# A change to a kernel

A Trainium2 kernel in raw Bass. Each change is traced through the code before it is run; then its result is given, and at the end why.

## The inputs

From the reference program:

~~~python
D_MODEL = 2048
BATCH = 1
SEQ = 256
DEPTH = 1
DEC_BATCH = 8
DEC_SEQ = 4
PAST_LEN = 2048
PAGE_SIZE = 128
MIX_A = D_MODEL // 2
MIX_B = D_MODEL - MIX_A
A_HEAD = 64
A_HEADS = MIX_A // A_HEAD
A_DECAY_RANK = 64
A_ICL_RANK = 64
A_GATE_RANK = 128
A_GN_EPS = A_HEAD * 1e-5
B_HEADS = 4
B_DV = MIX_B // B_HEADS
B_DQK = B_DV // 2
B_CONV = 4
B_CHUNK = 64
PEER_HEADS = 8
PEER_NKEYS = 128
PEER_NEXP = PEER_NKEYS * PEER_NKEYS
PEER_DKEY = 256
PEER_TOPK = 16
PEER_BLOCK = 128
NORM_EPS = 1e-6
A_SHIFT_COLS = 3 * MIX_A + A_DECAY_RANK + A_ICL_RANK + A_GATE_RANK
B_QK_COLS = 2 * B_HEADS * B_DQK
B_REST_COLS = 2 * MIX_B + 2 * B_HEADS
N_IN = A_SHIFT_COLS + B_QK_COLS + B_REST_COLS
A_SPLITS = (MIX_A, 2 * MIX_A, 3 * MIX_A, 3 * MIX_A + A_DECAY_RANK, 3 * MIX_A + A_DECAY_RANK + A_ICL_RANK)
B_SPLITS = (MIX_B, 2 * MIX_B, 2 * MIX_B + B_HEADS)
kernel_name = 'hybrid_rwkv7_mlstm_peer_step'
~~~

The reference program's inputs, by name, type and shape:

~~~text
x_prompt: float32 [1, 256, 2048]
x_sample: float32 [8, 4, 2048]
c_prompt: float32 [1, 2048]
c_sample: float32 [8, 2048]
state_rwkv_shift: float32 [1, 8, 3328]
state_rwkv_wkv: float32 [1, 8, 16, 64, 64]
state_mlstm_conv: float32 [1, 8, 3, 1024]
state_mlstm_C: float32 [1, 8, 4, 128, 256]
state_mlstm_n: float32 [1, 8, 4, 128]
state_mlstm_m: float32 [1, 8, 4]
w_ada: float32 [1, 2048, 12288]
b_ada: float32 [1, 12288]
norm_mix_g: float32 [1, 2048]
w_in: float32 [1, 2048, 6408]
a_mu: float32 [1, 3328]
a_w0: float32 [1, 1024]
a_w2: float32 [1, 64, 1024]
a_a0: float32 [1, 1024]
a_a2: float32 [1, 64, 1024]
a_g2: float32 [1, 128, 1024]
a_kk: float32 [1, 1024]
a_ka: float32 [1, 1024]
a_rk: float32 [1, 16, 64]
a_lnw: float32 [1, 1024]
a_lnb: float32 [1, 1024]
b_conv_w: float32 [1, 4, 1024]
b_conv_b: float32 [1, 1024]
b_ig_bias: float32 [1, 4]
b_fg_bias: float32 [1, 4]
b_norm_g: float32 [1, 1024]
w_out: float32 [1, 2048, 2048]
norm_ffn_g: float32 [1, 2048]
peer_wq: float32 [1, 2048, 2048]
peer_keys: float32 [1, 2, 8, 128, 128]
peer_u: float32 [1, 16384, 2048]
peer_v: float32 [1, 16384, 2048]
w_ada_final: float32 [2048, 4096]
b_ada_final: float32 [4096]
norm_final_g: float32 [2048]
~~~

## The kernel

This version passes the check below. Parts that the changes do not touch are left out, as marked.

~~~python
import math
from contextlib import ExitStack
import numpy as np
import concourse.bass as bass
from concourse import mybir
F32 = mybir.dt.float32
F32R = mybir.dt.float32r
U32 = mybir.dt.uint32
ALU = mybir.AluOpType
ACT = mybir.ActivationFunctionType
AX = mybir.AxisListType
P = 128
D = 2048
KT = D // P
TP, NB, TS = 256, 8, 4
SM = NB * TS
N = TP + SM
NS = NB + 1
MIX = D // 2
MT = MIX // P
AH, AHD = 16, 64
# ... lines 22 to 25 left out
L = 64
# ... lines 27 to 29 left out
PH, NK, TOPK = 8, 128, 16
# ... lines 31 to 42 left out
PRM, PRM_N = columns([
# ... lines 44 to 47 left out
RING_SLOTS = 4
# ... lines 49 to 54 left out
M_SILC = M_CST1 + (CST1_N + 7) // 8 * 8
AUX, AUX_N = columns([("n0", NB * BH), ("m0", NB), ("conv", MT * NB * 3), ("shift", AT * NB), ("wg", KT * 36),
                      ("w2", MIX), ("a2", MIX), ("g2", MIX)])
M_AUX = M_SILC + KT * 32
M_ADAS = M_AUX + (AUX_N + 7) // 8 * 8
M_YMIX = M_ADAS + D
M_H = M_YMIX + KT * N
M_Q = M_H + KT * N
QUARTER = NK // 4
# ... lines 64 to 66 left out
M_ACTS = M_H2HI + KT * N
M_VACT = M_ACTS + 2 * QUARTER * N
M_PICKT = M_VACT + 8 * N
M_X1 = 45200
# ... lines 71 to 80 left out
def constants():
# ... lines 82 to 118 left out
    comp = np.zeros((P, 38))
# ... lines 120 to 133 left out
    def link(self, ins):
        self.n = self.n + 1
        ins.then_inc(self.sem, 1)
        self.eng.wait_ge(self.sem, self.n)
def build(nc, T):
    ctx = ExitStack()
    with ctx:
        kept = ctx.enter_context(nc.sbuf_tensor("kept", [P, M_BASE], F32))
        staged = ctx.enter_context(nc.sbuf_tensor("staged", [P, ARENA - M_BASE], F32))
        ps = [ctx.enter_context(nc.psum_tensor(f"bank{i}", [P, 512], F32)) for i in range(8)]
        sems = {}
        def S(name):
            if name not in sems:
                sems[name] = ctx.enter_context(nc.semaphore(name))
            return sems[name]
        def words(at, *dims, rows=P, first=0):
            mem, at = (kept, at) if at < M_BASE else (staged, at - M_BASE)
            v = mem[first:first + rows, at:at + math.prod(dims)]
            if len(dims) > 1:
                names = "abcd"[:len(dims)]
                v = v.rearrange(f"p ({' '.join(names)}) -> p {' '.join(names)}", **dict(zip(names[1:], dims[1:])))
            return v
        def cst0(name, rows=P):
            return words(M_CST0 + CST0[name][0], CST0[name][1], rows=rows)
        def cst1(name, *dims, rows=P):
            return words(M_CST1 + CST1[name][0], *(dims or (CST1[name][1],)), rows=rows)
        def prm(name, i=None, n=1, rows=P, first=0):
            at, size = PRM[name]
            return words(M_PRM + at + (i or 0), n if i is not None else size, rows=rows, first=first)
        def aux(name, *dims, rows=P):
            return words(M_AUX + AUX[name][0], *(dims or (AUX[name][1],)), rows=rows)
# ... lines 165 to 168 left out
        blk = cst1("blk")
# ... lines 170 to 175 left out
        ymix = words(M_YMIX, KT, N)
# ... lines 177 to 232 left out
        low = words(za + 2 * MT * N, 2, N)
        ar = words(M_Q, MT, 2, N)
        b0 = M_Q + 2 * MT * N
# ... lines 236 to 244 left out
        headed = words(M_AUX, N, rows=64, first=64)
# ... lines 246 to 248 left out
        m2 = m1 + 5 * AH * L
# ... lines 250 to 264 left out
        tn = words(M_AUX + AUX["wg"][0], 2, N)
        hrt = words(m2, 2, N)
# ... lines 267 to 272 left out
        assert s0 + 1024 <= m2
        vm, SAm = words(m2, 4, NB, AHD), words(m2 + 2 * HW, 4, NB, AHD)
        G_s = words(M_AUX + AUX["a2"][0], 2, 2, 2, 2 * SM)
        Ti_s, Tt_s, X_s, mk_s = (words(M_AUX + AUX["a2"][0] + 4 * HS + e * HS, 4, SM) for e in range(4))
        SA_s = words(M_AUX + AUX["w2"][0], 4, AHD)
# ... lines 278 to 291 stand in the diff
        sc = words(m4, 3, GR, NK)
        rest = words(m4 + 3 * GR * NK, GR, NK)
        eq = words(m4 + 3 * GR * NK, PH * TOPK, TOPK)
        assert 4 * GR * NK <= QUARTER * N
# ... lines 296 to 319 left out
        def parts(name, at, *dims):
            t = nc.alloc_sbuf_tensor_at(name, [P, math.prod(dims)], F32R, offset=base + 4 * at)[:, :]
            if len(dims) > 1:
                names = "abcd"[:len(dims)]
                t = t.rearrange(f"p ({' '.join(names)}) -> p {' '.join(names)}", **dict(zip(names[1:], dims[1:])))
            return t
        ring_lo = parts("ring_lo", M_RING, RING_SLOTS, D)
        hi_front = [parts("hi_front0", q5, D), parts("hi_front1", M_ADAS, D)]
        hi_peer = parts("hi_peer", M_HI2, 2, D)
        h_hi, h_lo = parts("h_hi", q5 + D, KT, N), parts("h_lo", M_H, KT, N)
        assert q5 + D + KT * N <= za
        early = [words(q5 + D + KT * N + b * D, D) for b in range(2)]
        assert (q5 + D + KT * N) % 8 == 0 and q5 + D + KT * N + 2 * D <= za + MT * N
# ... lines 333 to 338 stand in the diff
            names = " ".join("xyz"[:len(v.shape) - 2])
            return v[..., TP:N].rearrange(f"p {names} (b t) -> p {names} b t", t=TS)
        ADA_TILES, Z_TILES = KT, 2 * AT - 2
        n_ada0 = 0
        n_z = n_ada0 + 2 * ADA_TILES
        n_ada1 = n_z + 50
        n_wo = n_ada1 + 4 * ADA_TILES
        n_q = n_wo + KT
# ... lines 347 to 351 left out
        used = S("weights_used")
        def arrived(eng, n, i=0):
            eng.wait_ge(landed[n % RING_SLOTS], (i + (n // RING_SLOTS + 1)) * 16)
        def dense_index(n):
            return n - n_z if n < n_ada1 else n - n_wo + 50
        def acts_split_n(n):
# ... lines 358 to 367 stand in the diff
        XN_ORDER = [0, 1, 3, 2] + [kt for b in range(5, KT, 2) for kt in (b, b - 1)]
        HI_ORDER = [0, 1, 2, 4] + [kt for b in range(3, KT - 3, 2) for kt in (b, b + 3)] + [13, 15]
# ... lines 370 to 374 left out
        HEAD_ORDER = (0, 4, 1, 5, 2, 6, 3, 7)
        def head_bank(f):
            return 2 * (f // 4) + f % 2
        def head_rows(f, n=8):
            return slice(64 + 32 * (f // 4), 64 + 32 * (f // 4) + n)
# ... lines 380 to 396 left out
        def ada_bank(j, quarter):
            return ps[4 + quarter] if j < 2 else ps[6 + quarter % 2]
        def turn_bank(j):
            return ps[1] if j < 2 else ps[7]
        def parts_turned(j):
# ... lines 402 to 408 stand in the diff
        def _(sp):
            def load(n, src, i=0, wait=True):
                if wait:
                    sp.wait_ge(used, i * RING_SLOTS + (n - RING_SLOTS + 1))
                sp.dma_start(ring[n % RING_SLOTS], src).then_inc(landed[n % RING_SLOTS], 16)
            def ada(j):
                part = ada_order[j]
                w, at = (T["w_ada"], part * D) if part < 6 else (T["w_adaf"], (part - 6) * D)
                for b in range(4):
                    for q in range(4):
                        n = ada_tile(j, b) + q
                        src = w[q * 512:(q + 1) * 512, at + b * 512:at + (b + 1) * 512]
                        if n >= RING_SLOTS:
                            sp.wait_ge(used, n - RING_SLOTS + 1)
                        sp.dma_start(ring[n % RING_SLOTS].rearrange("p (k c) -> p k c", k=4),
                                     src.rearrange("(k p) c -> p k c", p=P)).then_inc(landed[n % RING_SLOTS], 16)
# ... lines 425 to 435 left out
            def load_early(q, body, i=0):
                at = G_A * D + body * 512
                cols = slice(at, at + 512) if isinstance(i, int) else bass.ds(i * 512 + at, 512)
# ... lines 439 to 459 left out
            with sp.Fori(0, 5) as i:
                load_body(4, AT + 4, 0, i=i)
            with sp.Fori(0, 2) as i:
                load_body(24, 0, 5, i=i)
            load_body(32, 8, 7, last=True)
# ... lines 465 to 471 stand in the diff
            v_dram = T["peer_v"].rearrange("(a b) d -> b a d", b=NK)
            for s, (what, q) in enumerate(segments):
# ... lines 474 to 486 left out
                else:
                    for half in range(2):
                        with sp.Fori(0, SEG // 16) as i:
                            for j in range(8):
# ... lines 491 to 493 left out
                                sp.wait_ge(used, i * 8 + (n - RING_SLOTS + 1))
                                sp.dma_start(ring[n % RING_SLOTS].rearrange("p (b d) -> p b d", b=2),
                                             src.rearrange("b a d -> a b d")).then_inc(landed[n % RING_SLOTS], 16)
# ... lines 497 to 505 left out
        def _(pool):
# ... lines 507 to 514 left out
            def lo(n, i=0):
                for c in range(2):
                    cols = slice(c * D // 2, (c + 1) * D // 2)
                    pool.wait_ge(S("hi_ready"), i * 8 + (2 * dense_index(n) + c + 1))
                    pool.tensor_tensor(ring_lo[:, n % RING_SLOTS, cols], ring[n % RING_SLOTS][:, cols],
                                       hi_slot(n)[:, cols].bitcast(F32), ALU.subtract).then_inc(S("lo_ready"), 1)
            def lo_tiles(n, count):
                with pool.Fori(0, count // RING_SLOTS) as i:
                    for j in range(RING_SLOTS):
                        lo(n + j, i)
# ... lines 525 to 545 left out
            for p in range(PAIRS):
# ... lines 547 to 562 left out
                if p == 0:
                    pool.wait_ge(S("rk_made"), 2)
                    pool.tensor_tensor(k, k, over(prm("rk"), 2, N), ALU.mult).then_inc(S("rk_ready"), 1)
# ... lines 566 to 572 left out
            pool.tensor_tensor(vm, over(vtok_s2, 2, NB), over(over(cst1("seq"), 1, 4), 3, AHD), ALU.mult).then_inc(S("vm_ready"), 1)
            pool.wait_ge(S("state_step"), CH)
            pool.dma_start(T["wkv_p"], state).then_inc(S("wkv_stored"), 16)
# ... lines 576 to 581 stand in the diff
            def pool_low(kt):
# ... lines 583 to 589 stand in the diff
                pool.wait_ge(S("xn_ready"), xn_made(kt))
                pool.tensor_scalar(h2_kt, h2_kt, mods[:, SH_C, kt, 0:1], None, ALU.add).then_inc(S("pool_shift"), 1)
# ... lines 592 to 604 left out
        def _(pe):
            def matmul(out, lhsT, rhs, start=True, stop=True):
                return pe.matmul(out, lhsT, rhs, start=start, stop=stop)
            def turn(out, in_):
                return pe.transpose(out, in_, ident[0:in_.shape[0], 0:in_.shape[0]])
            def norm_sum(sq, first, bank, parts, step=0):
                for kt in range(parts):
                    if kt == 0 or step:
                        pe.wait_ge(S("squares"), first + kt * step)
                    mm = matmul(ps[bank][:, 0:N], ones, sq[:, kt, :], kt == 0, kt == parts - 1)
# ... lines 615 to 621 stand in the diff
                mm.then_inc(S("ada_turned"), 1)
            def ada_step(j, quarter, q):
# ... lines 624 to 630 stand in the diff
                arrived(pe, n)
                for i in range(4):
                    for g in range(4):
                        mm = matmul(out[32 * g:32 * g + 32, 0:P], silc[:, 4 * q + i, :],
# ... lines 635 to 646 stand in the diff
                    pe.wait_ge(S("ada_copied"), i + 8)
                for k_ in range(4):
# ... lines 649 to 653 left out
            def early_turn(i):
                pe.wait_ge(S("ada_copied"), i + 9)
                matmul(ps[7][:, bass.ds(i * (4 * NS), 4 * NS)], early_row, cst1("fold")).then_inc(S("ada_turned"), 1)
# ... lines 657 to 660 left out
            def dense(n, hi, lo, i, bank, split=None, middle=None):
                w_hi, w_lo = hi_slot(n), ring_lo[:, n % RING_SLOTS]
                for kt in range(KT):
                    if kt == 8 and middle is not None:
                        early_step(i, middle)
                    if kt % 8 == 0:
                        pe.wait_ge(S("lo_ready"), i * 8 + (2 * dense_index(n) + kt // 8 + 1))
                    if split == "h2":
# ... lines 669 to 679 stand in the diff
                w = P if b < 2 else SM
                for q in range(3):
# ... lines 682 to 694 left out
            def gate_part(b):
                pe.wait_ge(S("act_split"), SPLIT_BASE["h"] + 5 * (b + 1))
# ... lines 697 to 708 left out
            gate_part(3).then_inc(S("gates_ready"), 1)
            pe.wait_ge(S("mods_raw"), 1)
            with pe.Fori(0, EARLY_BODIES) as i:
                for j in range(4):
                    pe.wait_ge(S("z_free"), i * 4 + (j + 1))
                    dense(n_z + j, h_hi, h_lo, i, j % 2, "h", {0: 0, 2: 3}.get(j))
# ... lines 715 to 724 stand in the diff
            pe.wait_ge(S("exp_done"), 2)
            for u in range(2 * BH):
# ... lines 727 to 733 left out
            pe.wait_ge(S("z_free"), 52)
# ... lines 735 to 770 left out
            for h in range(BH):
# ... lines 772 to 810 left out
                matmul(ps[4][:, DV + 1:DV + 1 + NB], ktok_s[0:SM, h, :], cst1("seq", rows=SM)).then_inc(S("upd_ready"), 1)
# ... lines 812 to 815 left out
            for f in range(MT):
                for q, w in enumerate((aux("w2"), aux("a2"))):
                    if f >= 2:
                        pe.wait_ge(S("low_used"), 2 * (f - 2) + q + 1)
                    matmul(ps[2 * q + f % 2][:, 0:N], w[PART[q], f * P:(f + 1) * P], low[PART[q], 0, :]).then_inc(S("low_sum"), 1)
            pe.wait_ge(S("kksq_ready"), 1)
# ... lines 822 to 836 stand in the diff
            for p in range(PAIRS):
                pt = slice(p * P, (p + 1) * P)
                ct = [slice((2 * p + j) * L, (2 * p + j + 1) * L) for j in range(2)]
# ... lines 840 to 1068 left out
            pe.wait_ge(S("y_taken"), CH + 1)
            for f in range(MT):
# ... lines 1071 to 1088 stand in the diff
                    dense(n_wo + j, y_hi, y_lo, i, j % 2, "y")
            pe.wait_ge(S("squares"), 1 + KT)
            matmul(ps[2][:, 0:N], ones, x1sq[:, 0, :], True, False)
            pe.wait_ge(S("x1_squared"), KT + 1)
            matmul(ps[2][:, 0:N], ones, x1sq[:, 1 + (KT - 1) % 2, :], False, True).then_inc(S("square_sum"), 1)
            pe.wait_ge(S("out_free"), KT + 2)
# ... lines 1095 to 1143 left out
            def v_tile(n, i, first, last, taken, gelus=None):
# ... lines 1145 to 1151 left out
                for dt, e in turns:
# ... lines 1153 to 1158 left out
                    cols = slice((e * 8 + dt) * P, (e * 8 + dt + 1) * P)
# ... lines 1160 to 1192 left out
        def _(act):
            chain = Chain(act, S("act_step"))
            eps = prm("eps", 0)
            def activate(out, in_, func, **kw):
                return act.activation(out, in_, func, **kw)
            def copy(out, in_):
                return act.activation(out, in_, ACT.Copy)
            def root(out, in_, scale, bias):
                return act.activation(out, in_, ACT.Sqrt, bias=bias, scale=scale)
            def norm_root(roots, c, bank):
                act.wait_ge(S("square_sum"), c)
                root(roots[:, 0, :], ps[bank][:, 0:N], 1.0 / D, eps).then_inc(S("norm_root"), 1)
            def ada_take(j, quarter):
                act.wait_ge(used, ada_tile(j, quarter) + 4)
                copy(adas[:, quarter * P:(quarter + 1) * P], ada_bank(j, quarter)[:, 0:P]).then_inc(S("ada_copied"), 1)
            def ada_store(j):
# ... lines 1209 to 1222 stand in the diff
                act.wait_ge(S("early_used"), i * 4 + 4 * (first + 1))
                act.wait_ge(S("ada_turned"), i + (first + 5))
                copy(early_row, ps[6][:, 0:P]).then_inc(S("ada_copied"), 1)
            def hi(n, i=0):
                act.wait_ge(landed[n % RING_SLOTS], (i + (n // RING_SLOTS + 1)) * 16)
                if n >= n_z + 2:
                    act.wait_ge(used, i * 4 + (n - 1))
# ... lines 1230 to 1237 stand in the diff
            act.dma_start(words(M_CST1, CST1_N), T["cst1"]).then_inc(S("const_in"), 16)
            for half in range(2):
                act.dma_start(xT[:, half * 8:(half + 1) * 8], T["x"][:, half * 8:(half + 1) * 8]).then_inc(S("const_in"), 16)
            for name, src, dst in (("n0", T["n0"], aux("n0")), ("m0", T["m0"], aux("m0", rows=BH)),
                                   ("conv", T["conv0"], aux("conv")), ("shift", T["shift0"], aux("shift")),
                                   ("wg", T["w_g"], aux("wg")), ("w2", T["w2"], aux("w2")), ("a2", T["a2"], aux("a2")),
                                   ("g2", T["g2"], aux("g2"))):
                act.dma_start(dst, src).then_inc(S("aux_in"), 16)
            act.wait_ge(S("cond_in"), 16)
            activate(csig, craw, ACT.Sigmoid).then_inc(S("cond_sig"), 1)
# ... lines 1248 to 1255 left out
            copy(wg_hi, aux("wg", KT, 36)).then_inc(S("act_hi"), 1)
            for b in range(4):
# ... lines 1258 to 1262 left out
                kts = slice(4 * b, 4 * b + 4)
# ... lines 1264 to 1344 left out
            def decays(h):
                act.wait_ge(S("d_ready"), h + 1)
                activate(dd[:, 0, 0:TP + P], dd[:, 0, 0:TP + P], ACT.Exp, scale=-1.0)
                activate(dd[0:SM, 0, TP + P:DW], dd[0:SM, 0, TP + P:DW], ACT.Exp, scale=-1.0).then_inc(S("d_exp"), 1)
            ada_more(1)
            decays(0)
            for h in range(BH):
                act.wait_ge(S("num_ready"), 3 * h + 1)
                copy(past, ps[0][:, 0:DV]).then_inc(S("head_taken"), 1)
# ... lines 1354 to 1356 left out
                activate(hsq, hh, ACT.Square).then_inc(S("head_taken"), 1)
                act.wait_ge(S("ms_ready"), h + 1)
                root(rec[:, 1, :], ps[3][:, 0:N], 1.0 / DV, eps).then_inc(S("ms_root"), 1)
# ... lines 1360 to 1362 left out
            act.wait_ge(S("c_new"), BH)
            for f in range(MT):
# ... lines 1365 to 1372 stand in the diff
            ins.then_inc(S("ka_ready"), 1)
            ada_more(4)
# ... lines 1375 to 1377 left out
            activate(ar[:, :, 0, :], sig, ACT.Exp, scale=rate).then_inc(S("decays_ready"), 1)
            activate(ar[:, :, 1, :], lg, ACT.Exp, scale=rate).then_inc(S("decays_ready"), 1)
            act.wait_ge(S("k_new"), 1)
            activate(kd, lg, ACT.Exp, scale=-rate).then_inc(S("decays_ready"), 1)
# ... lines 1382 to 1385 left out
            for p in range(PAIRS):
                for u, dst in enumerate((vtok2, ktok2, G, AV)):
                    for half in range(2):
# ... lines 1389 to 1392 left out
                        copy(out, ps[4 + half][:, :].rearrange("p (h x) -> p h x", h=8)).then_inc(S("tok_done"), 1)
# ... lines 1394 to 1431 left out
            copy(ktok_s2.rearrange("p h x -> p (h x)"), ps[1][:, 0:256]).then_inc(S("tok_done"), 1)
            act.wait_ge(S("x_sum"), X_SUMS + 2)
            copy(X_s.rearrange("p h t -> p (h t)"), ps[0][:, 0:4 * SM]).then_inc(S("x_copied"), 1)
# ... lines 1435 to 1440 left out
            copy(SA_s.rearrange("p h i -> p (h i)"), ps[1][:, 0:256]).then_inc(S("sa_copied"), 1)
# ... lines 1442 to 1447 left out
            for fi in range(2):
# ... lines 1449 to 1476 stand in the diff
                    act.wait_ge(S("inputs_ready"), 12)
                    copy(h2_hi[:, :, TP:N], h2[:, :, TP:N]).then_inc(S("act_hi"), 1)
                if kt in H2_POOL:
                    act.wait_ge(S("pool_shift"), H2_POOL.index(kt) + 1)
                    copy(h2_hi[:, kt, 0:TP], h2[:, kt, 0:TP]).then_inc(S("act_hi"), 1)
                else:
                    act.wait_ge(S("xn_ready"), xn_made(kt))
                    activate(h2_hi[:, kt, 0:TP], h2[:, kt, 0:TP], ACT.Identity, bias=mods[:, SH_C, kt, 0:1]
                             ).then_inc(S("act_hi"), 1)
            with act.Fori(0, KT // 4) as i:
                for j in range(4):
                    act.wait_ge(used, i * 4 + (n_q + j + 1))
                    hi(n_q + j + 2, i)
                    copy(qT[:, bass.ds(i * 4 + j, 1)].rearrange("p o n -> p (o n)"), ps[j % 2][:, 0:N]).then_inc(S("q_free"), 1)
# ... lines 1491 to 1496 left out
            for s, (what, q) in enumerate(segments):
                n0 = n_p + s * SEG
                def tile(i, j, ahead=True):
                    act.wait_ge(used, i * 4 + (n0 + j + 1))
# ... lines 1501 to 1563 left out
        def _(dve):
# ... lines 1565 to 1567 left out
            stt = dve.scalar_tensor_tensor
            def ts(out, in_, s1, s2, op0, op1=None):
                if op1 is None:
                    return dve.tensor_scalar(out, in_, s1, None, op0)
                return dve.tensor_scalar(out, in_, s1, s2, op0, op1)
# ... lines 1573 to 1585 stand in the diff
            dve.wait_ge(S("norm_root"), 1)
            link(dve.reciprocal(rms[:, 1, :], rms[:, 0, :]))
            dve.wait_ge(S("act_hi"), 1)
            tt(wg_lo, aux("wg", KT, 36), wg_hi.bitcast(F32), ALU.subtract).then_inc(S("act_split"), 1)
# ... lines 1590 to 1598 left out
            for b in range(4):
                kts = slice(4 * b, 4 * b + 4)
                m = mods[:, SH_A, kts]
                dve.wait_ge(S("mods_raw"), 2 + b)
                tt(m, m, over(prm("bada", SH_A * KT + 4 * b, 4), 2, NS), ALU.add).then_inc(S("inputs_ready"), 1)
                dve.wait_ge(S("inputs_ready"), 1 + 2 * b + 1)
                tt(hs[:, kts], hs[:, kts], over(mods[:, SH_A, kts, 1:], 3, TS), ALU.add).then_inc(S("inputs_ready"), 1)
                for kt in range(4 * b, 4 * b + 4):
                    dve.wait_ge(S("act_hi"), HI_BASE["h"] + 5 * b + kt % 4 + 1)
                    stt(out=h_lo[:, kt, 0:TP], in0=hT[:, kt, 0:TP], scalar=mods[:, SH_A, kt, 0:1],
                        in1=h_hi[:, kt, 0:TP].bitcast(F32), op0=ALU.add, op1=ALU.subtract).then_inc(S("act_split"), 1)
# ... lines 1610 to 1645 left out
            link(dve.tensor_copy(row["g2"], row["g"]))
# ... lines 1647 to 1768 left out
            ts(omk, prm("ka"), -1.0, 1.0, ALU.mult, ALU.add)
            tt(sq, kk, kk, ALU.mult).then_inc(S("kksq_ready"), 1)
            dve.wait_ge(S("c_stored1"), 32)
            for f in range(MT):
# ... lines 1773 to 1781 stand in the diff
            link(tt(cen[:, 1], end, centre, ALU.subtract))
            link(tt(cen[:, 1, :, 0:CH - 1], cen[:, 1, :, 0:CH - 1], cen[:, 0, :, 1:CH], ALU.add))
            lgp = lg[:, :, 0:TP].rearrange("p f (c t) -> p f c t", t=L)
            link(tt(lgp, lgp, over(cen[:, 0], 3, L), ALU.subtract))
            tt(sigf, lgf, sigf, ALU.subtract).then_inc(S("logs_ready"), 1)
# ... lines 1787 to 1793 stand in the diff
            dve.wait_ge(S("decays_ready"), 1)
            stt(out=ar[:, :, 0, :], in0=kk, scalar=-1.0, in1=ar[:, :, 0, :], op0=ALU.mult, op1=ALU.mult)
            def operand(step, cols):
                if step == 0:
                    tt(ar[:, :, 1, cols], r[:, :, cols], ar[:, :, 1, cols], ALU.mult)
                elif step == 1:
                    tt(B[:, :, cols], B[:, :, cols], kd[:, :, cols], ALU.mult).then_inc(S("ops_ready"), 1)
                else:
                    tt(kd[:, :, cols], k[:, :, cols], kd[:, :, cols], ALU.mult).then_inc(S("ops_ready"), 1)
# ... lines 1803 to 1882 left out
            tt(SAm, over(SA_s, 2, NB), over(over(cst1("seq"), 1, 4), 3, AHD), ALU.mult).then_inc(S("sam_ready"), 1)
            for fi in range(2):
                dve.wait_ge(S("wkv_sum"), fi + 1)
                for g in range(4):
# ... lines 1887 to 1889 left out
                    tt(s_f, s_f, over(cen_s[:, 2 * g + fi, :], 2, AHD), ALU.mult).then_inc(S("wkv_new"), 1)
            for f in range(MT):
                dve.wait_ge(S("mean_sum"), f + 1)
# ... lines 1893 to 1913 stand in the diff
            sums = x1sq[:, 0]
            dve.memset(x1sq[:, 2], 0.0)
            link(dve.memset(sums, 0.0))
            link(stt(out=gain2, in0=mods[:, SC_C], scalar=1.0, in1=over(prm("gffn"), 2, NS), op0=ALU.add, op1=ALU.mult))
            base = chain.n
            with dve.Fori(0, KT // 4) as i:
                chain.n = i * 4 + base
                for j in range(4):
                    dve.wait_ge(S("x1_squared"), i * 4 + (j + 1))
                    dve.wait_ge(S("squares"), i * 4 + (j + 1))
                    tt(sums, sums, x1sq[:, 1 + (j + 1) % 2], ALU.add).then_inc(S("squares"), 1)
                    dve.wait_ge(used, i * 4 + (n_wo + j + 1))
                    dve.wait_ge(S("out_free"), i * 4 + (j + 2))
# ... lines 1927 to 1929 left out
                    gated_add(ps[j % 2], at(x1), ga[:, 0:1], ga[:, 1:NS]).then_inc(S("out_free"), 1)
            chain.n = base + KT
            dve.wait_ge(S("out_free"), KT + 2)
# ... lines 1933 to 2126 left out
def tiled(w):
    c = w.shape[1] // P
    return np.ascontiguousarray(w.reshape(KT, P, c, P).transpose(2, 1, 0, 3)).reshape(c, P, D)
# ... lines 2130 to 2132 left out
def kernel(x_prompt, x_sample, c_prompt, c_sample, state_rwkv_shift, state_rwkv_wkv, state_mlstm_conv,
# ... lines 2134 to 2140 left out
    A = lambda a: np.asarray(a)
    c0, c1 = constants()
    prm = np.zeros((P, PRM_N), f)
# ... lines 2144 to 2163 left out
    a2[64:128] = A(a_a2)[0]
    x = np.concatenate([A(x_prompt)[0], A(x_sample).reshape(SM, D)])
    c = np.concatenate([A(c_prompt), A(c_sample)])
    u = A(peer_u)[0].reshape(NK, NK, KT, P)
# ... lines 2168 to 2174 stand in the diff
        "shift0": by_tile(A(state_rwkv_shift)[0]).reshape(P, -1),
        "conv0": A(state_mlstm_conv)[0].reshape(NB, 3, MT, P).transpose(3, 2, 0, 1).reshape(P, -1),
        "wkv0": A(state_rwkv_wkv)[0].reshape(NB, MT, 2, AHD, AHD).transpose(2, 4, 1, 0, 3).reshape(P, MT, NB, AHD),
        "c0": A(state_mlstm_C)[0].transpose(1, 2, 0, 3),
# ... lines 2179 to 2201 left out
    return tuple(np.ascontiguousarray(a) for a in out)
~~~

## The check

Each version is built for the chip and then run in the instruction-level simulator with its race detector on. The run must end, and the outputs must be finite and agree with the reference within bounds. A version can fail by a data race, a semaphore race, a deadlock, NaN or inf, wrong values, a read of memory that it has not written, or a refusal by the build. The simulator fills memory that was never written with NaN and refuses most reads of bytes that still belong to an earlier tile.

## Change 1, to the kernel above

~~~diff
--- before.py
+++ after.py
@@ -278,14 +278,18 @@
         Yt = words(M_AUX + AUX["w2"][0] + 256, 2, 2, AHD)
         h2 = words(M_H2, KT, N)
         x1 = words(M_X1, KT, N)
-        keys = words(30100, KT, NK)
+        keys = words(30520, KT, NK)
         qT = words(M_ACTS, KT, N)
-        assert M_ACTS + KT * N <= 30100 and 30100 + KT * NK <= M_ACTS + QUARTER * N
+        assert M_ACTS + KT * N <= 30520 and 30520 + KT * NK <= M_ACTS + QUARTER * N
         m4 = M_ACTS + QUARTER * N
         x1sq = words(m4, KT, N)
         rms2 = words(m4 + KT * N, 2, N)
+        gain2_at = m4 + KT * N + 2 * N
         gain2 = words(m4 + KT * N + 2 * N, KT, NS)
         xt_s = words(m4 + KT * N + 2 * N + KT * NS, SM)
+        ysq_mix = words(b0, MT, N)
+        m_hi_out = (b0 + MT * N + 7) // 8 * 8
+        assert m4 + 3 * N <= m_hi_out and m_hi_out + D <= gain2_at
         m_yhi = (m4 + KT * N + 2 * N + KT * NS + SM + 7) // 8 * 8
         assert m_yhi + KT * N <= m2
         GR = 2 * PH
@@ -333,6 +337,8 @@
         wg_at = za + MT * N
         wg_hi, wg_lo = parts("wg_hi", wg_at, KT, 36), parts("wg_lo", wg_at + KT * 36, KT, 36)
         y_hi, y_lo = parts("y_hi", m_yhi, KT, N), parts("y_lo", M_YMIX, KT, N)
+        hi_out = [parts("hi_out0", m_hi_out, D), parts("hi_out1", m2, D)]
+        assert m2 + D <= M_X1 and m_yhi + KT * N <= m2
         h2_hi, h2_lo = parts("h2_hi", M_H2HI, KT, N), parts("h2_lo", M_H2, KT, N)
         act_hi, act_lo = parts("act_hi", M_VACT, 2, 2, N), parts("act_lo", M_VACT + 4 * N, 2, 2, N)
         def samp(v):
@@ -358,10 +364,10 @@
             s = (n - n_p) // SEG
             return SEG * sum(what == "v" for what, _ in segments[:s]) + (n - n_p) % SEG
         def hi_slot(n):
-            return hi_front[n % 2] if n < n_ada1 else hi_peer[:, n % 2]
-        SPLITS = {"h": (4, 5), "y": (8, 1), "h2": (8, 1)}
-        HI_BASE = {"h": 1, "y": 21, "h2": 23}
-        SPLIT_BASE = {"h": 1, "y": 21, "h2": 23}
+            return hi_front[n % 2] if n < n_ada1 else hi_out[n % 2] if n < n_q else hi_peer[:, n % 2]
+        SPLITS = {"h": (4, 5), "y": (8, 1)}
+        HI_BASE = {"h": 1, "y": 21, "h2": 30}
+        SPLIT_BASE = {"h": 1, "y": 21, "h2": 30}
         YN_POOL = [kt for kt in range(KT) if kt % 2 == 1]
         H2_POOL = list(range(3, KT, 2))
         H2_DVE = [kt for kt in range(KT) if kt not in H2_POOL]
@@ -402,7 +408,8 @@
             return j + 10 if j else 1
         def parts_stored(j):
             return j + 3 if j else 1
-        EARLY_BODIES = 8
+        EARLY_PARTS = 2
+        EARLY_BODIES = 4 * EARLY_PARTS
         ada_places = []
         block = ctx.enter_context(nc.Block())
         @block.sync
@@ -465,7 +472,7 @@
             tiles(n_z + 36, T["w_in"], 12, 12)
             for j in range(2):
                 load_z(48 + j, 24 + j)
-            for j in range(4, 8):
+            for j in range(2 + EARLY_PARTS, 8):
                 ada(j)
             tiles(n_wo, T["w_out"], KT)
             tiles(n_q, T["w_q"], KT)
@@ -576,6 +583,8 @@
             pool.wait_ge(S("wkv_new"), MT)
             pool.dma_start(T["wkv_s"], wkv_s).then_inc(S("wkv_stored"), 16)
             pool.wait_ge(S("wkv_stored"), 32)
+            for j in range(2):
+                lo(n_wo + j)
             pool.wait_ge(S("gated"), MT)
             pool.dma_start(x1, T["x"]).then_inc(S("reloaded"), 16)
             pool.dma_start(keys, T["keys"]).then_inc(S("reloaded"), 16)
@@ -583,7 +592,9 @@
                 pool.wait_ge(S("act_hi"), h2_high(kt))
                 pool.tensor_tensor(h2_lo[:, kt, 0:TP], h2[:, kt, 0:TP], h2_hi[:, kt, 0:TP].bitcast(F32),
                                    ALU.subtract).then_inc(S("pool_split"), 1)
-            lo_tiles(n_wo, KT)
+            for j in range(2, RING_SLOTS):
+                lo(n_wo + j)
+            lo_tiles(n_wo + RING_SLOTS, KT - RING_SLOTS)
             lo(n_q)
             for kt in H2_POOL:
                 h2_kt = h2[:, kt, 0:TP]
@@ -615,7 +626,7 @@
                 mm.then_inc(S("square_sum"), 1)
             def ada_turn(j):
                 pe.wait_ge(S("ada_copied"), 4 * (j + 1))
-                if j >= 4:
+                if j >= 2 + EARLY_PARTS:
                     pe.wait_ge(S("mods_raw"), parts_stored(j - 1))
                 for b in range(4):
                     mm = matmul(turn_bank(j)[:, b * 4 * NS:(b + 1) * 4 * NS], adas[:, b * P:(b + 1) * P], cst1("fold"))
@@ -624,7 +635,7 @@
                 nth = 4 * j + quarter
                 if q == 0 and j:
                     pe.wait_ge(S("ada_copied"), nth - 3 if j == 1 else nth - 1)
-                if q == 0 and j >= 4 and quarter == 1:
+                if q == 0 and j >= 2 + EARLY_PARTS and quarter == 1:
                     pe.wait_ge(S("mods_raw"), parts_stored(j - 1))
                 out = ada_bank(j, quarter)
                 n = ada_tile(j, quarter) + q
@@ -635,12 +646,12 @@
                                     ring[n % RING_SLOTS][:, i * 512 + g * P:i * 512 + (g + 1) * P],
                                     q == i == 0, q == i == 3)
                 mm.then_inc(used, 1)
-                if quarter == 0 and (j == 1 or j > 4) and q == 3:
+                if quarter == 0 and (j == 1 or j > 2 + EARLY_PARTS) and q == 3:
                     ada_turn(j - 1)
             def ada_quarter(j, quarter):
                 for q in range(4):
                     ada_step(j, quarter, q)
-            pending = [(j, quarter, q) for j in range(4, 8) for quarter in range(4) for q in range(4)]
+            pending = [(j, quarter, q) for j in range(2 + EARLY_PARTS, 8) for quarter in range(4) for q in range(4)]
             def early_step(i, q):
                 pe.wait_ge(S(f"early{q % 2}_landed"), i * 32 + 16 * (q // 2 + 1))
                 if q == 0:
@@ -669,11 +680,15 @@
                         if kt % 4 == 0:
                             pe.wait_ge(S("act_split"), SPLIT_BASE["h2"] + 1 + sum(t < kt + 4 for t in H2_DVE))
                             pe.wait_ge(S("pool_split"), sum(t < kt + 4 for t in H2_POOL))
+                    elif split == "y":
+                        if kt % 8 == 0:
+                            pe.wait_ge(S("act_split"), SPLIT_BASE["y"] + (1 if kt == 0 else 1 + MT))
                     elif split and kt % SPLITS[split][0] == 0:
                         pe.wait_ge(S("act_split"), SPLIT_BASE[split] + SPLITS[split][1] * (kt // SPLITS[split][0] + 1))
                     cols = slice(kt * P, (kt + 1) * P)
+                    ka = (kt + MT) % KT if split == "y" else kt
                     for e, (w, a) in enumerate(((w_hi, hi), (w_hi, lo), (w_lo, hi))):
-                        mm = matmul(ps[bank][:, 0:N], w[:, cols], a[:, kt, :], kt == 0 and e == 0,
+                        mm = matmul(ps[bank][:, 0:N], w[:, cols], a[:, ka, :], kt == 0 and e == 0,
                                     kt == KT - 1 and e == 2)
                 mm.then_inc(used, 1)
             def turn_picks(b):
@@ -715,10 +730,10 @@
                     if j < 2:
                         early_step(i, j + 1)
                 early_turn(i)
-            with pe.Fori(0, 4) as i:
+            with pe.Fori(0, 12 - EARLY_BODIES) as i:
                 for j in range(4):
-                    pe.wait_ge(S("z_free"), i * 4 + (32 + j + 1))
-                    dense(n_z + 32 + j, h_hi, h_lo, i, j % 2, "h")
+                    pe.wait_ge(S("z_free"), i * 4 + (4 * EARLY_BODIES + j + 1))
+                    dense(n_z + 4 * EARLY_BODIES + j, h_hi, h_lo, i, j % 2, "h")
             for j in range(2):
                 pe.wait_ge(S("z_free"), 48 + j + 1)
                 dense(n_z + 48 + j, h_hi, h_lo, 0, j % 2, "h")
@@ -822,15 +837,15 @@
             for f in range(MT):
                 one = 6 - 2 * (f % 4)
                 mm = matmul(ps[4][head_rows(f, 32), 0:N], cst1("comp")[:, one:one + 32], sq[:, f, :], f % 4 == 0, f % 4 == 3)
-            mm.then_inc(S("kk_sum"), 1)
+            mm.then_inc(S("head_sum"), 1)
             ada_more(4)
             pe.wait_ge(S("low_used"), 2 * MT)
-            pe.wait_ge(S("kk_inverse"), 1)
+            pe.wait_ge(S("head_inverse"), 1)
             for i, f in enumerate(HEAD_ORDER):
                 if i >= 4:
                     pe.wait_ge(S("kk_done"), i - 3)
                 matmul(ps[head_bank(f)][:, 0:N], cst1("sel")[head_rows(f), (f % 4) * P:(f % 4 + 1) * P],
-                       words(M_AUX, N, rows=8, first=head_rows(f).start)).then_inc(S("kk_spread"), 1)
+                       words(M_AUX, N, rows=8, first=head_rows(f).start)).then_inc(S("head_spread"), 1)
             ada_more(4)
             pe.wait_ge(S("kk_done"), MT)
             pe.wait_ge(S("ops_ready"), 1)
@@ -1071,18 +1086,22 @@
                 if f >= 4:
                     pe.wait_ge(S("centred"), f - 3)
                 matmul(ps[f % 4][:, 0:N], blk, ymix[:, f, :]).then_inc(S("mean_sum"), 1)
-            pe.wait_ge(S("centred"), MT)
             for f in range(MT):
                 pe.wait_ge(S("ysq_ready"), f + 1)
-                if f >= 2:
-                    pe.wait_ge(S("var_root"), f - 1)
-                    pe.wait_ge(S("gated"), f - 1)
-                matmul(ps[f % 2][:, 0:N], blk, tn[:, f % 2, :]).then_inc(S("var_sum"), 1)
-                matmul(ps[2 + f % 2][:, 0:N], aux("g2")[:, f * P:(f + 1) * P], low[:, 1, :]).then_inc(S("gate_sum"), 1)
+                one = 6 - 2 * (f % 4)
+                mm = matmul(ps[4][head_rows(f, 32), 0:N], cst1("comp")[:, one:one + 32], ysq_mix[:, f, :], f % 4 == 0, f % 4 == 3)
+            mm.then_inc(S("head_sum"), 1)
             assert not pending
             ada_turn(7)
-            pe.wait_ge(S("gated"), MT)
-            pe.wait_ge(S("var_root"), MT)
+            pe.wait_ge(S("head_inverse"), 2)
+            for i, f in enumerate(HEAD_ORDER):
+                if i >= 4:
+                    pe.wait_ge(S("gated"), i - 3)
+                matmul(ps[head_bank(f)][:, 0:N], cst1("sel")[head_rows(f), (f % 4) * P:(f % 4 + 1) * P],
+                       words(M_AUX, N, rows=8, first=head_rows(f).start)).then_inc(S("head_spread"), 1)
+                if i >= 2:
+                    pe.wait_ge(S("gated"), i - 1)
+                matmul(ps[4 + i % 2][:, 0:N], aux("g2")[:, f * P:(f + 1) * P], low[:, 1, :]).then_inc(S("gate_sum"), 1)
             with pe.Fori(0, KT // 4) as i:
                 for j in range(4):
                     pe.wait_ge(S("out_free"), i * 4 + (j + 1))
@@ -1209,14 +1228,14 @@
                 act.wait_ge(S("ada_turned"), parts_turned(j))
                 copy(mods[:, ada_order[j]].rearrange("p k s -> p (k s)"),
                      turn_bank(j)[:, 0:KT * NS]).then_inc(S("mods_raw"), 1)
-            pending = [(j, q) for j in range(4, 8) for q in range(4)]
+            pending = [(j, q) for j in range(2 + EARLY_PARTS, 8) for q in range(4)]
             ada_steps = [0]
             def ada_more(count):
                 assert ada_places[len(ada_steps) - 1] == count
-                ada_steps.append(min(ada_steps[-1] + count, 64))
-                while 16 - len(pending) < ada_steps[-1] // 4:
+                ada_steps.append(min(ada_steps[-1] + count, 96 - 16 * EARLY_PARTS))
+                while 24 - 4 * EARLY_PARTS - len(pending) < ada_steps[-1] // 4:
                     j, q = pending.pop(0)
-                    if q == 0 and j > 4:
+                    if q == 0 and j > 2 + EARLY_PARTS:
                         ada_store(j - 1)
                     ada_take(j, q)
             def early_take(i, first):
@@ -1230,8 +1249,6 @@
                 for c in range(2):
                     cols = slice(c * D // 2, (c + 1) * D // 2)
                     copy(hi_slot(n)[:, cols], ring[n % RING_SLOTS][:, cols]).then_inc(S("hi_ready"), 1)
-            def split_hi(src, dst, half, name):
-                copy(dst[:, half * 8:(half + 1) * 8], src[:, half * 8:(half + 1) * 8]).then_inc(S("act_hi"), 1)
             act.dma_start(craw, T["c"]).then_inc(S("cond_in"), 16)
             act.dma_start(words(M_PRM, PRM_N), T["prm"]).then_inc(S("const_in"), 16)
             act.dma_start(words(M_CST0, CST0_N), T["cst0"]).then_inc(S("const_in"), 16)
@@ -1365,8 +1382,8 @@
                 for q, dst, bias in ((0, sig, "w0"), (1, B, "a0")):
                     act.wait_ge(S("low_sum"), 2 * f + q + 1)
                     activate(dst[:, f, :], ps[2 * q + f % 2][:, 0:N], ACT.Sigmoid, bias=prm(bias, f)).then_inc(S("low_used"), 1)
-            act.wait_ge(S("kk_sum"), 1)
-            root(headed, ps[4][64:128, 0:N], 1.0, prm("zero", 0, rows=64, first=64)).then_inc(S("kk_root"), 1)
+            act.wait_ge(S("head_sum"), 1)
+            root(headed, ps[4][64:128, 0:N], 1.0, prm("zero", 0, rows=64, first=64)).then_inc(S("head_root"), 1)
             act.wait_ge(S("low_used"), 2 * MT)
             for f in range(MT):
                 ins = activate(kd[:, f, :], B[:, f, :], ACT.Identity, bias=omk[:, f:f + 1], scale=prm("ka", f))
@@ -1449,28 +1466,33 @@
                 ins = copy(ymix[:, fi:MT:2, TP:N], ps[2][:, fi * P:(fi + 1) * P].rearrange("p (g t) -> p g t", g=4))
             ins.then_inc(S("y_taken"), 1)
             ada_more(3)
+            act.wait_ge(S("centred"), 1)
+            copy(y_hi[:, MT:KT], ymix[:, MT:KT]).then_inc(S("act_hi"), 1)
             for f in range(MT):
                 act.wait_ge(S("centred"), f + 1)
-                if f >= 2:
-                    act.wait_ge(S("var_sum"), f - 1)
-                activate(tn[:, f % 2, :], ymix[:, f, :], ACT.Square).then_inc(S("ysq_ready"), 1)
-                act.wait_ge(S("var_sum"), f + 1)
-                root(hrt[:, f % 2, :], ps[f % 2][:, 0:N], 1.0 / AHD, prm("gneps", 0)).then_inc(S("var_root"), 1)
+                activate(ysq_mix[:, f, :], ymix[:, f, :], ACT.Square).then_inc(S("ysq_ready"), 1)
+            hi(n_wo)
+            act.wait_ge(S("head_sum"), 2)
+            root(headed, ps[4][64:128, 0:N], 1.0 / AHD, prm("gneps", 0, rows=64, first=64)).then_inc(S("head_root"), 1)
+            hi(n_wo + 1)
             ada_places.append(0)
             ada_more(0)
             ada_store(7)
-            hi(n_wo)
-            hi(n_wo + 1)
-            act.wait_ge(S("gated"), MT)
-            for half in range(2):
-                split_hi(ymix, y_hi, half, "y")
-            with act.Fori(0, KT // 4) as i:
+            for i, f in enumerate(HEAD_ORDER):
+                act.wait_ge(S("gated"), i + 1)
+                copy(y_hi[:, f], ymix[:, f]).then_inc(S("act_hi"), 1)
+            def square_out(i, j, m):
+                act.wait_ge(used, i * 4 + (n_wo + m + 1))
+                act.wait_ge(S("out_free"), i * 4 + (m + 3))
+                activate(x1sq[:, 1 + j % 2, :], x1[:, bass.ds(i * 4 + m, 1)].rearrange("p o n -> p (o n)"), ACT.Square
+                         ).then_inc(S("x1_squared"), 1)
+                hi(n_wo + m + 2, i)
+            with act.Fori(0, KT // 4 - 1) as i:
                 for j in range(4):
-                    act.wait_ge(used, i * 4 + (n_wo + j + 1))
-                    act.wait_ge(S("out_free"), i * 4 + (j + 3))
-                    activate(x1sq[:, 1 + j % 2, :], x1[:, bass.ds(i * 4 + j, 1)].rearrange("p o n -> p (o n)"), ACT.Square
-                             ).then_inc(S("x1_squared"), 1)
-                    hi(n_wo + j + 2, i)
+                    square_out(i, j, j)
+            with act.Fori(0, 1) as i:
+                for j in range(4):
+                    square_out(i, j, KT - 4 + j)
             norm_root(rms2, 2, 2)
             for at, kt in enumerate(HI_ORDER):
                 if at == 2:
@@ -1573,13 +1595,6 @@
             def add_bias(first, count):
                 m = mods[:, first:first + count].rearrange("p m k s -> p (m k) s")
                 link(tt(m, m, over(prm("bada", first * KT, count * KT), 2, NS), ALU.add))
-            def split_lo(src, hi, dst, name):
-                for half in range(2):
-                    kts = slice(half * 8, (half + 1) * 8)
-                    dve.wait_ge(S("act_hi"), HI_BASE[name] + half + 1)
-                    if name == "h":
-                        dve.wait_ge(S("gates_ready"), half + 1)
-                    tt(dst[:, kts], src[:, kts], hi[:, kts].bitcast(F32), ALU.subtract).then_inc(S("act_split"), 1)
             dve.wait_ge(S("cond_sig"), 1)
             link(dve.memset(silc, 0.0))
             tt(silc[:, :, 0:NS], craw, csig, ALU.mult).then_inc(S("inputs_ready"), 1)
@@ -1773,9 +1788,9 @@
                 dve.wait_ge(S("low_used"), 2 * f + 1)
                 ins = dve.tensor_tensor_scan(lg[:, f, :], cst1("wreset"), sig[:, f, :], 0.0, ALU.mult, ALU.add)
             link(ins)
-            dve.wait_ge(S("kk_root"), 1)
+            dve.wait_ge(S("head_root"), 1)
             link(ts(headed, headed, 1e-12, None, ALU.max))
-            dve.reciprocal(headed, headed).then_inc(S("kk_inverse"), 1)
+            dve.reciprocal(headed, headed).then_inc(S("head_inverse"), 1)
             centre, end = lg[:, :, L // 2 - 1:TP:L], lg[:, :, L - 1:TP:L]
             dve.tensor_copy(cen[:, 0], centre)
             dve.tensor_copy(cen_s, lg[:, :, TP + TS - 1:N:TS])
@@ -1787,7 +1802,7 @@
             dve.wait_ge(S("ka_ready"), 1)
             tt(kf, kf, kdf, ALU.mult).then_inc(S("k_new"), 1)
             for i, f in enumerate(HEAD_ORDER):
-                dve.wait_ge(S("kk_spread"), i + 1)
+                dve.wait_ge(S("head_spread"), i + 1)
                 tt(kk[:, f, :], kk[:, f, :], ps[head_bank(f)][:, 0:N], ALU.mult).then_inc(S("kk_done"), 1)
             dve.wait_ge(S("kk_done"), MT)
             link(tt(B, B, kk, ALU.mult))
@@ -1893,21 +1908,29 @@
                 stt(out=ymix[:, f, :], in0=ps[f % 4][:, 0:N], scalar=-1.0 / AHD, in1=ymix[:, f, :], op0=ALU.mult,
                     op1=ALU.add).then_inc(S("centred"), 1)
             dve.wait_ge(S("bonus_ready"), 1)
-            for f in range(MT):
+            dve.wait_ge(S("act_hi"), HI_BASE["y"] + 1)
+            tt(y_lo[:, MT:KT], ymix[:, MT:KT], y_hi[:, MT:KT].bitcast(F32), ALU.subtract).then_inc(S("act_split"), 1)
+            dve.wait_ge(S("head_root"), 2)
+            dve.reciprocal(headed, headed).then_inc(S("head_inverse"), 1)
+            def low_part(i):
+                f = HEAD_ORDER[i]
+                dve.wait_ge(S("act_hi"), HI_BASE["y"] + 1 + i + 1)
+                tt(y_lo[:, f], ymix[:, f], y_hi[:, f].bitcast(F32), ALU.subtract).then_inc(S("act_split"), 1)
+            for i, f in enumerate(HEAD_ORDER):
                 y = ymix[:, f, :]
-                dve.wait_ge(S("var_root"), f + 1)
-                link(dve.reciprocal(hrt[:, f % 2, :], hrt[:, f % 2, :]))
-                link(stt(out=y, in0=y, scalar=prm("lnw", f), in1=hrt[:, f % 2, :], op0=ALU.mult, op1=ALU.mult))
+                dve.wait_ge(S("head_spread"), MT + i + 1)
+                link(stt(out=y, in0=y, scalar=prm("lnw", f), in1=ps[head_bank(f)][:, 0:N], op0=ALU.mult, op1=ALU.mult))
                 link(stt(out=y, in0=y, scalar=prm("lnb", f), in1=k[:, f, :], op0=ALU.add, op1=ALU.add))
-                dve.wait_ge(S("gate_sum"), f + 1)
-                tt(y, ps[2 + f % 2][:, 0:N], y, ALU.mult).then_inc(S("gated"), 1)
+                dve.wait_ge(S("gate_sum"), i + 1)
+                tt(y, ps[4 + i % 2][:, 0:N], y, ALU.mult).then_inc(S("gated"), 1)
+                if i:
+                    low_part(i - 1)
+            low_part(MT - 1)
             def gated_add(src, dst, gate, gate_s):
                 own = src[:, TP:N].rearrange("p (b t) -> p b t", t=TS)
                 link(tt(own, own, over(gate_s, 2, TS), ALU.mult))
                 stt(out=dst[:, 0:TP], in0=src[:, 0:TP], scalar=gate, in1=dst[:, 0:TP], op0=ALU.mult, op1=ALU.add)
                 return tt(dst[:, TP:N], src[:, TP:N], dst[:, TP:N], ALU.add)
-            dve.wait_ge(S("gated"), MT)
-            split_lo(ymix, y_hi, y_lo, "y")
             dve.wait_ge(S("mods_raw"), parts_stored(7))
             add_bias(2, 6)
             dve.wait_ge(S("reloaded"), 32)
@@ -2168,7 +2191,7 @@
     ins = {
         "x": by_tile(x), "c": by_tile(c), "prm": prm, "cst0": c0, "cst1": c1,
         "w_ada": A(w_ada)[0], "w_adaf": A(w_ada_final), "w_in": tiled(w_in0[:, 0:6400]), "w_g": w_g.reshape(P, -1),
-        "w_out": tiled(A(w_out)[0]), "w_q": tiled(A(peer_wq)[0]),
+        "w_out": tiled(np.roll(A(w_out)[0], -MIX, axis=0)), "w_q": tiled(A(peer_wq)[0]),
         "peer_u": np.ascontiguousarray(u.transpose(1, 3, 2, 0)).reshape(NK, P, D), "peer_v": A(peer_v)[0],
         "keys": A(peer_keys)[0].transpose(3, 0, 1, 2).reshape(P, 2 * PH, NK),
         "w2": w2, "a2": a2, "g2": A(a_g2)[0],
~~~

### Trace

1. The diff, in order.
- Layout: `keys` moves from 30100 to 30520; new `ysq_mix` at `b0`, new `m_hi_out`, asserts.
- New `hi_out` pair at `m_hi_out` and `m2`. `hi_slot` gets a third range, and HI_BASE and SPLIT_BASE for h2 become 30.
- `EARLY_PARTS = 2` replaces literals in SP, PE and ACT.
- Pool: `lo(n_wo)` and `lo(n_wo+1)` move ahead of the `gated` wait; the rest is split.
- PE: "y" dense waits twice and rotates `ka`. `kk_sum`, `kk_inverse`, `kk_spread` and `kk_root` become `head_*`. Variance sums go to ps[4]; spreads use ps[0..3] and gates ps[4..5].
- ACT: `ysq_mix`, a second `headed` root, `y_hi` copied in nine pieces, the square loop split 3+1.
- DVE: new gating order with `low_part`; `split_lo` is removed.
- Host: `w_out` rows are rolled by -MIX.

2. Does EARLY_PARTS alter any count? 2+2=4, 4*2=8 bodies, 12-8=4 trips, 96-32=64, 24-8=16, and 4*EARLY_BODIES=32. All equal the old literals.

3. Tile numbers: n_z=32, n_ada1=82, n_wo=82+64=146, n_q=162. `hi_slot(146)` is `hi_out[0]`, 147 is `hi_out[1]` and 161 is `hi_out[1]`. 162 is `hi_peer[:, 0]`. In the ACT loop trips 0..2 produce tiles 148..159. The `Fori(0, 1)` with m=12..15 produces 160, 161, 162, 163. A single four-trip loop would have frozen the wrong buffer for 162; the split avoids that. Pool makes 146, 147, 148, 149, then 3 trips of 4 from 150 to 161, then `lo(n_q)`. Its expected `hi_ready` is still 2*dense_index+c+1, with i*8 per trip. The counts agree.

4. Are ring_lo and the hi slots free? `hi(n)` waits `used` ≥ n-1, so tile n-2, the last user of that slot, is complete. `lo(n)` follows `hi_ready` and overwrites tile n's own words in the ring, where SP's load had waited for tile n-4 to be complete. For 146 and 147 all ada tiles before them must be used. PE has `assert not pending` before its spread, and the last ada steps precede it. SP loads need only earlier `used` counts. No cycle.

5. Counts of act_hi: h ends at 1+20=21. y adds one copy of `ymix[:, MT:KT]` and eight singles, giving 30, the new h2 base. act_split: y adds one upper half plus eight `low_part`s, also 21+9=30. Dense y waits 22 at kt=0 and 1+8+21=30 at kt=8. `low_part(i)` waits 21+1+i+1: 23 for i=0 and 30 for i=7. They match.

6. Does the contraction still pair rows? At kt=0, ka=8; at kt=8, ka=0; at kt=15, ka=7. `np.roll(..., -MIX)` puts old row 1024 at row 0, so weight tile kt is old tile (kt+8)%16. It is `w_out` that is rolled, before `tiled`. The pairing holds.

7. Variance: comp columns `one:one + 32` with one = 6, 4, 2, 0 put two heads per f on 8 rows of partitions 64.. or 96... f=0..3 accumulate into one quadrant and f=4..7 into the next. Each group opens with start at f%4==0. The Trainium skill's PSUM page says the clear reaches the bank by the written quadrants, so the second start leaves the first sums. Root uses scale 1/AHD and bias gneps at rows 64..127; unused rows give sqrt(eps), which is finite. The reciprocal then spreads through `sel` as for kk. Values are the same normalisation.

8. Second use of `head_sum`, `head_root`, `head_inverse`: waits for 2, each incremented once before. `head_spread` waits MT+i+1, from 9 to 16, after eight earlier ones. The old `headed` readers on PE precede the PE increment that ACT awaits. Consistent.

9. Banks in the gated phase. HEAD_ORDER 0,4,1,5,2,6,3,7 gives banks 0,2,1,3,0,2,1,3. At i=4 bank 0 is rewritten after gated ≥ 1; at i=7 bank 3 after gated ≥ 4. Gate bank 4+i%2 is rewritten after gated ≥ i-1, whose reader was i-2. ps[4] is first read by the ACT root, and PE waits `head_inverse` 2 behind it. Mean banks 0..3 were read by DVE before its reciprocal. Could dense j=0 hit ps[0] while DVE still reads it, given the removed `gated` MT wait? The last gate waits gated ≥ 6, and bank 0's final reader is i=4, gated 5. Bank 1, reader i=6, is first written by j=1, after j=0's kt=8 wait of 30, which follows all gated. That closes. ps[5]'s last reader before gating lies in omitted lines; PE at least waits `y_taken` CH+1.

10. In-place order on ymix. ACT squares all f before the root; DVE changes ymix f only after `head_spread`. Then gated, ACT `y_hi[:, f]`, act_hi, DVE `low_part`. The upper half: ACT copies after centred 1, then DVE subtracts in place. Its mLSTM writer is in omitted lines, long before on the head queues.

11. Memory of the new buffers. `ysq_mix` (2304 words) lies over the `b0` area; `hi_out0` follows it. Asserts put it above x1sq's three used slots (m4+864) and at or below gain2. It may reach rms2 at m4+4608, but `norm_root` writes after `square_sum` 2, after all 16 dense tiles. DVE memsets of x1sq slots 0 and 2 may meet `ysq_mix`; they follow gated MT, so PE reads are done. `hi_out1` is exactly vm's m2..m2+2048 (4*8*64). vm's PE readers precede `wkv_sum`, then DVE, then centred. `m2 + D <= M_X1` keeps x1's reload apart. `keys` at 30520 ends at 32568; its DMA waits gated MT, and the assert bounds it below m4. Whether another live buffer sits there, or wkv_s lies under a new one, is in omitted lines.

12. Does y_hi, now written from centred 1 on, touch k or low, still read by gating? `low` is at za+2*MT*N, while y_hi ends by m2 inside the old chunk temporaries, m1=m2-5120. It starts at m4+5360. k's address is in omitted lines; nothing printed sets it there.

13. Deadlock: DVE waits act_hi 22, which ACT gives after centred 1. ACT's `hi(n_wo)` needs no DVE. Pool's two early `lo`s need only ACT before `gated`. ACT's `ada_store(7)` needs PE's `ada_turn(7)`, ahead of PE's `head_inverse` wait. No loop is found. Each new DVE instruction has one PSUM input at most, which is legal.

14. Weighing: no certain fault appears. The riskiest access is dense tile 0 writing ps[0] during gating, closed by `pe.wait_ge(S("gated"), i - 1)` at i=7. Next is the reuse of the `b0` area, whose old readers are partly omitted. The forecast is a pass.

Verdict before the run: it passes the check (chance of passing: 77 in 100).

### Result

The version passed the check.

## Why change 1 passed

A near version read memory that it had not written, or went out of bounds:

~~~text
RuntimeError: Attempt to read data for sbuf tensor hi_peer_52 (id: 11) accessed memory that's potentially conflicting with
  - staged (line 142, 
~~~

From that version to this one:

~~~diff
--- before.py
+++ after.py
@@ -1482,11 +1482,16 @@
                 act.wait_ge(S("gated"), i + 1)
                 copy(y_hi[:, f], ymix[:, f]).then_inc(S("act_hi"), 1)
-            with act.Fori(0, KT // 4) as i:
+            def square_out(i, j, m):
+                act.wait_ge(used, i * 4 + (n_wo + m + 1))
+                act.wait_ge(S("out_free"), i * 4 + (m + 3))
+                activate(x1sq[:, 1 + j % 2, :], x1[:, bass.ds(i * 4 + m, 1)].rearrange("p o n -> p (o n)"), ACT.Square
+                         ).then_inc(S("x1_squared"), 1)
+                hi(n_wo + m + 2, i)
+            with act.Fori(0, KT // 4 - 1) as i:
                 for j in range(4):
-                    act.wait_ge(used, i * 4 + (n_wo + j + 1))
-                    act.wait_ge(S("out_free"), i * 4 + (j + 3))
-                    activate(x1sq[:, 1 + j % 2, :], x1[:, bass.ds(i * 4 + j, 1)].rearrange("p o n -> p (o n)"), ACT.Square
-                             ).then_inc(S("x1_squared"), 1)
-                    hi(n_wo + j + 2, i)
+                    square_out(i, j, j)
+            with act.Fori(0, 1) as i:
+                for j in range(4):
+                    square_out(i, j, KT - 4 + j)
             norm_root(rms2, 2, 2)
             for at, kt in enumerate(HI_ORDER):
~~~

The easiest break was the hand-over from `hi_out` to `hi_peer` at n_q = 162. `hi_slot(n)` picks its buffer in Python while a `Fori` body is traced, so `i` cannot change the choice.

The near version traced `hi(n_wo + j + 2, i)` once for tiles 148 to 151, all in `hi_out`. On its fourth trip, j = 2 and 3 stand for tiles 162 and 163, so their high parts also went to `hi_out`. Pool's `lo(n_q)` and the first w_q `dense` take tile 162 from `hi_peer[:, 0]`, and `lo(n_q + 1)` and the next `dense` take tile 163 from `hi_peer[:, 1]`, which nobody had filled for them. The message names a read of `hi_peer_52` over bytes that conflict with `staged`. It does not name the instruction; Pool's `lo(n_q)` is the likely first reader.

The passing version stops the shared body with `act.Fori(0, KT // 4 - 1)`. It then traces `square_out(i, j, KT - 4 + j)` with m = 12 to 15, so `hi_slot` sees 160 to 163 and the last two resolve to `hi_peer`. The waits keep their values: `landed` for tile 162 needs (162 // 4 + 1) * 16 = 656, as (3 + 150 // 4 + 1) * 16 did. The rule comes from the code and fits the message.

On a chip. No chip run of this version is shown, and a pass in the simulator leaves that open.

The trace in hindsight. The forecast was right. Step 3 decided it: it places 162 in `hi_peer[:, 0]` and says a single four-trip loop would have frozen the wrong buffer, which the near version's run bears out.

Step 4 has one detail that the waits in `hi` carry only for 147: "For 146 and 147 all ada tiles before them must be used". `hi(146)`'s own wait is for `used` 145, which covers tiles 0 to 144; of the two own waits only that of `hi(147)`, with 146, asks for tile 145.

Steps 9 to 12 leaned partly on left-out lines: earlier readers of ps[5], writers of `ymix`'s upper half, readers of `vm`, and other data near `keys`, `k` and the `b0` area. The pass settles these for the simulator's check only.

To carry over. When a change adds a range to a Python-level buffer choice such as `hi_slot`, check every `Fori` body that works ahead: its last trip must fall in the range picked at tracing, and the buffer written must be the one the next phase reads.
